# A change to a kernel

A Trainium2 kernel in Tile for eight cores. Each change is traced through the code before it is run; then its result is given, and at the end why.

## The inputs

From the reference program:

~~~python
D_MODEL = 2048
BATCH = 1
SEQ = 256
DEPTH = 2
N_MIXERS = 2
N_MOBA = (DEPTH + 1) // 2
N_RET = DEPTH // 2
MOBA_HEAD_DIM = 128
MOBA_HEADS = D_MODEL // MOBA_HEAD_DIM
MOBA_BLOCK = 256
MOBA_TOPK = 3
MOBA_Q_CHUNK = 32
ROPE_THETA = 10000.0
RET_HEADS = max(4, D_MODEL // 256)
RET_QK_DIM = D_MODEL // RET_HEADS
RET_V_DIM = 2 * D_MODEL // RET_HEADS
RET_CHUNK = 256
GN_EPS = 1e-5
FFN_DIM = 256 * ((8 * D_MODEL // 3 + 255) // 256)
CONV_WIDTH = 3
LN_EPS = 1e-5
DEEPNORM_ALPHA = (2 * DEPTH) ** 0.25
DEEPNORM_BETA = (8 * DEPTH) ** -0.25
PAD_MULT = math.lcm(MOBA_BLOCK, RET_CHUNK, MOBA_Q_CHUNK)
kernel_name = "moba_retnet_convffn_deepnorm_hybrid"
_drawn_inputs = setup_float32
def setup_float32(seed: int = 0) -> dict:
    key = jax.random.key(0)
    ks = jax.random.split(key, 14)
    D, F = D_MODEL, FFN_DIM
    nrm = lambda k, shape, scale: jax.random.normal(k, shape, jnp.float32) * scale
    return {
        "x": nrm(ks[0], (BATCH, SEQ, D), 1.0),
        "moba_wqkv": nrm(ks[1], (N_MOBA, D, 3 * D), D ** -0.5),
        "moba_wo": nrm(ks[2], (N_MOBA, D, D), D ** -0.5 * DEEPNORM_BETA),
        "ret_wq": nrm(ks[3], (N_RET, D, RET_HEADS * RET_QK_DIM), D ** -0.5),
        "ret_wk": nrm(ks[4], (N_RET, D, RET_HEADS * RET_QK_DIM), D ** -0.5),
        "ret_wv": nrm(ks[5], (N_RET, D, RET_HEADS * RET_V_DIM), D ** -0.5),
        "ret_wg": nrm(ks[6], (N_RET, D, RET_HEADS * RET_V_DIM), D ** -0.5),
        "ret_wo": nrm(ks[7], (N_RET, RET_HEADS * RET_V_DIM, D),
                      (RET_HEADS * RET_V_DIM) ** -0.5 * DEEPNORM_BETA),
        "ffn_w_in": nrm(ks[8], (DEPTH, D, 2 * F), D ** -0.5),
        "ffn_conv_w": nrm(ks[9], (DEPTH, CONV_WIDTH, 2 * F), CONV_WIDTH ** -0.5),
        "ffn_conv_b": nrm(ks[10], (DEPTH, 2 * F), 0.01),
        "ffn_w_out": nrm(ks[11], (DEPTH, F, D), F ** -0.5 * DEEPNORM_BETA),
        "ln_g": 1.0 + nrm(ks[12], (DEPTH, 2, D), 0.02),
        "ln_b": nrm(ks[13], (DEPTH, 2, D), 0.02),
    }
def setup_float32(seed=0):
    import zlib
    import numpy as np
    out = dict(_drawn_inputs(seed))
    spreads = {}
    factors = {'ffn_conv_b': 8.0}
    for name, (base, spread) in spreads.items():
        noise = np.random.default_rng([zlib.crc32(name.encode()), seed]).standard_normal(out[name].shape)
        drawn = base * np.exp(spread * noise) if base else spread * noise
        out[name] = __import__('jax').numpy.asarray(drawn.astype(out[name].dtype))
    for name, factor in factors.items():
        out[name] = (out[name] * factor).astype(out[name].dtype)
    return out
def setup_inputs():
    return {k: jnp.asarray(v).astype(jnp.bfloat16) for k, v in setup_float32(0).items()}
~~~

## The kernel

This version passes the check below.

~~~python
import numpy as np
from concourse import mybir
import concourse.bass as bass
BF = mybir.dt.bfloat16
F32 = mybir.dt.float32
ACTF = mybir.ActivationFunctionType
ALU = mybir.AluOpType
AX = mybir.AxisListType
GROUPS = [list(range(8))]
D = 2048
FFN = 5632
FC = FFN // 8
ALPHA = 4.0 ** 0.25
NEG = -1.0e30
def input_shard_spec():
    s = ("core_a", "core_b", "hbm")
    return {
        "moba_wo": (None, s, None),
        "ret_wq": (None, None, s),
        "ret_wk": (None, None, s),
        "ret_wv": (None, None, s),
        "ret_wg": (None, None, s),
        "ret_wo": (None, s, None),
        "ffn_w_out": (None, s, None),
    }
def _tables():
    pos = np.arange(256, dtype=np.float32)
    invm = np.float32(10000.0) ** (-np.arange(0, 128, 2, dtype=np.float32) / np.float32(128))
    am = (pos[:, None] * invm[None, :]).astype(np.float32).T
    cm, sm = np.cos(am), np.sin(am)
    cos_m = np.concatenate([cm, cm], 0)
    sin_m = np.concatenate([-sm, sm], 0)
    invr = np.float32(10000.0) ** (-np.arange(0, 256, 2, dtype=np.float32) / np.float32(256))
    ar = (pos[:, None] * invr[None, :]).astype(np.float32).T
    rope = np.stack([cos_m, sin_m, np.cos(ar), np.sin(ar)], 1).astype(np.float32)
    i = np.arange(128)
    mask = np.where(i[None, :] <= i[:, None], 0.0, NEG).astype(np.float32)
    blk = ((i[:, None] // 8) == (i[None, :] // 8)).astype(np.float32) / 2048.0
    ident = np.eye(128, dtype=np.float32)
    misc = np.stack([mask, blk, ident], 1).astype(np.float32)
    lg = np.log1p(-np.exp2(-5.0 - np.arange(8, dtype=np.float32))).astype(np.float32)
    n = np.arange(256, dtype=np.float32)
    m = np.arange(128, dtype=np.float32)
    diff = n[None, :] - m[:, None]
    dec = np.where(diff[None] >= 0, np.exp(np.maximum(diff, 0.0)[None] * lg[:, None, None]), 0.0)
    dec = (dec / 16.0).astype(np.float32).reshape(8 * 128, 256)
    return rope, misc, dec
def kernel(tc, ins, outs):
    nc = tc.nc
    x = ins["x"]
    out = outs[0]
    rope_np, misc_np, dec_np = _tables()
    rope_d = nc.inline_tensor(rope_np)
    misc_d = nc.inline_tensor(misc_np)
    dec_d = nc.inline_tensor(dec_np)
    pid = nc.sync.partition_id()
    sync_dep = mybir.DependencyInfo(mybir.DependencyClass.Sync, mybir.DependencyReason.DATA)
    from contextlib import ExitStack
    es = ExitStack()
    with es:
        cst = es.enter_context(tc.sbuf_pool(name="cst", bufs=1))
        wp = es.enter_context(tc.sbuf_pool(name="wp", bufs=1))
        wk = es.enter_context(tc.sbuf_pool(name="wk", bufs=2))
        ex = es.enter_context(tc.sbuf_pool(name="ex", bufs=2))
        ps1 = es.enter_context(tc.psum_pool(name="ps1", bufs=3))
        ps3 = es.enter_context(tc.psum_pool(name="ps3", bufs=3))
        psm = es.enter_context(tc.psum_pool(name="psm", bufs=2))
        chain = []
        def load(dst, src, depth=3, small=False):
            i = nc.sync.dma_start(out=dst, in_=src)
            if small:
                return i
            if len(chain) >= depth:
                tc.add_manual_dep(i.ins, chain[-depth].ins.name, sync_dep, reason="dma throttle")
            chain.append(i)
            return i
        xn = [ex.tile([128, D], BF, name=f"xn{h}", tag="b4", bufs=7) for h in range(2)]
        misc = cst.tile([128, 3, 128], F32, name="misc")
        rope = cst.tile([128, 4, 256], F32, name="rope")
        dec = cst.tile([128, 256], F32, name="dec")
        load(xn[0][:, 0:1024], x[0, 0:128, 0:1024])
        nc.scalar.dma_start(out=misc[:], in_=misc_d[:])
        load(xn[0][:, 1024:2048], x[0, 0:128, 1024:2048])
        def w4(name, tag="w4"):
            return wp.tile([128, 2048], BF, name=name, tag=tag, bufs=12 if tag == "w4" else 6)
        def load_rows(ap, name, rows, cols, dyn=None, tag="w4"):
            per = 2048 // cols
            tiles = []
            for k0 in range(0, rows // 128, per):
                t = w4(f"{name}{k0}", tag)
                tv = t[:].rearrange("p (k c) -> p k c", k=per)
                csl = slice(0, cols) if dyn is None else bass.ds(dyn, cols)
                load(tv, ap[k0 * 128:(k0 + per) * 128, csl].rearrange("(k p) c -> p k c", p=128))
                tiles.append(tv)
            def acc(k, c0, c1):
                return tiles[k // per][:, k % per, c0:c1]
            return acc
        wqkv = ins["moba_wqkv"][0]
        aq = load_rows(wqkv, "mq", D, 256, pid * 256)
        load(rope[:], rope_d[:])
        ak = load_rows(wqkv, "mk", D, 256, pid * 256 + 2048)
        load(xn[1][:], x[0, 128:256, :])
        av = load_rows(wqkv, "mv", D, 256, pid * 256 + 4096)
        awo = load_rows(ins["moba_wo"][0], "mo", 256, 2048)
        hown = []
        for h in range(2):
            t = cst.tile([128, 256], BF, name=f"xo{h}")
            load(t[:], x[0, bass.ds(pid * 16 + h * 128, 16), :].rearrange("t (c f) -> (t c) f", c=8), small=True)
            hown.append(t)
        lnt = {}
        def load_ln(i, j):
            for nm in ("g", "b"):
                t = cst.tile([128, 256], BF, name=f"ln{nm}{i}{j}", tag=f"ln{nm}", bufs=4)
                src = ins["ln_" + nm][i, j, :].rearrange("(c f) -> c f", c=8).unsqueeze(0).broadcast_to([16, 8, 256])
                load(t[:], src, small=True)
                lnt[(nm, i, j)] = t
        load_ln(0, 0)
        def load_conv(l):
            cw = ins["ffn_conv_w"][l]
            cb = ins["ffn_conv_b"][l]
            st = cst.tile([16, 4, 128], BF, name=f"cst{l}")
            for gi in range(2):
                o = pid * FC + gi * FFN
                load(st[gi * 5:gi * 5 + 5, 0:3, :], cw[:, bass.ds(o, 640)].rearrange("q (i c) -> i q c", i=5), small=True)
                load(st[gi * 5:gi * 5 + 5, 3, :], cb[bass.ds(o, 640)].rearrange("(i c) -> i c", i=5), small=True)
                load(st[10:11, 0:3, gi * 64:gi * 64 + 64], cw[:, bass.ds(o + 640, 64)].unsqueeze(0), small=True)
                load(st[10:11, 3, gi * 64:gi * 64 + 64], cb[bass.ds(o + 640, 64)].unsqueeze(0), small=True)
            return st
        cstage = [load_conv(0), None]
        SPL = [(0, 384), (384, 704)]
        def load_ffn(l):
            wi = ins["ffn_w_in"][l]
            tiles = {}
            for ci, (c0, c1) in enumerate(SPL):
                w = c1 - c0
                for kk in range(0, 16, 4):
                    for gi in range(2):
                        t = wp.tile([128, 4, w], BF, name=f"wi{l}_{ci}_{kk}_{gi}", tag=f"wi{ci}", bufs=8)
                        load(t[:], wi[kk * 128:(kk + 4) * 128, bass.ds(pid * FC + gi * FFN + c0, w)].rearrange("(k p) c -> p k c", p=128))
                        tiles[(ci, kk // 4, gi)] = t
            return tiles
        def load_wout(l):
            wo = ins["ffn_w_out"][l]
            ts = []
            for k in range(6):
                n = 128 if k < 5 else 64
                t = wp.tile([128, 2048], BF, name=f"wo{l}_{k}", tag="wo", bufs=6)
                load(t[0:n, :], wo[k * 128:k * 128 + n, :])
                ts.append(t)
            return ts
        wi0 = load_ffn(0)
        wo0 = load_wout(0)
        load_ln(0, 1)
        load(dec[:], dec_d[bass.ds(pid * 128, 128), :])
        rq = load_rows(ins["ret_wq"][0], "rq", D, 256)
        rk = load_rows(ins["ret_wk"][0], "rk", D, 256)
        rv = load_rows(ins["ret_wv"][0], "rv", D, 512)
        rg = load_rows(ins["ret_wg"][0], "rg", D, 512)
        load_ln(1, 0)
        cstage[1] = load_conv(1)
        load_ln(1, 1)
        wi1 = load_ffn(1)
        rwo = load_rows(ins["ret_wo"][0], "ro", 512, 2048, tag="wo")
        wo1 = load_wout(1)
        ident = cst.tile([128, 128], BF, name="ident")
        nc.vector.tensor_copy(ident[:], misc[:, 2, :])
        blk = misc[:, 1, :]
        mask = misc[:, 0, :]
        nhalf = cst.tile([128, 1], F32, name="nhalf")
        nc.gpsimd.memset(nhalf[:], -0.5)
        def conv_consts(l):
            p = psm.tile([128, 4, 16], BF, name="cps", tag="m")
            for q in range(4):
                nc.tensor.transpose(p[:, q, 0:11], cstage[l][0:11, q, :], ident[0:11, 0:11])
            t = cst.tile([128, 4, 16], F32, name=f"cw{l}")
            nc.vector.tensor_copy(t[:, :, 0:11], p[:, :, 0:11])
            return t
        xT = [ex.tile([128, 16, 128], BF, name=f"xT{h}", tag="b4", bufs=7) for h in range(2)]
        def make_xT(h):
            for g in range(0, 16, 8):
                p = psm.tile([128, 8, 128], BF, name="xtp", tag="m")
                for k in range(8):
                    nc.tensor.transpose(p[:, k, :], xn[h][:, (g + k) * 128:(g + k + 1) * 128], ident[:])
                nc.vector.tensor_copy(xT[h][:, g:g + 4, :], p[:, 0:4, :])
                nc.scalar.copy(xT[h][:, g + 4:g + 8, :], p[:, 4:8, :])
        def reduce_scatter(part):
            m = ex.tile([128, 256], BF, name="rsm")
            with tc.collective(replica_groups=GROUPS, shared_outs=[m[:]], shared_ins=[part[:]], sems=1) as cc:
                (r,) = cc.sems
                n = cc.remote_dma_broadcast_einops(
                    m[:], part[:], remote_sem=r, reduce="R (S t) (c f) -> S (t c) f", op=ALU.add,
                    sizes={"S": 8, "t": 16, "c": 8, "f": 256})
                cc.wait_inc(r, n, acquire=[m[:]], acquire_for_writing=[part[:]])
            return m
        def all_gather(src, dst, pat, sizes=None):
            with tc.collective(replica_groups=GROUPS, shared_outs=[dst], sems=1) as cc:
                (r,) = cc.sems
                n = cc.remote_dma_broadcast_einops(dst, src, remote_sem=r, repeat=pat, sizes=sizes)
                cc.wait_inc(r, n, acquire=[dst])
        def exchange(i, j, h, mode, box):
            m = reduce_scatter(box["part", h])
            yield
            y = wk.tile([128, 256], F32, name="lny")
            s = wk.tile([128, 2], F32, name="lns")
            nc.vector.scalar_tensor_tensor(y[:], hown[h][:], ALPHA, m[:], op0=ALU.mult, op1=ALU.add, accum_out=s[:, 0:1])
            sq = wk.tile([128, 256], BF, name="lnsq")
            nc.scalar.activation(sq[:], y[:], ACTF.Square, accum_out=s[:, 1:2])
            yield
            pst = psm.tile([128, 2], F32, name="lnps", tag="m")
            nc.tensor.matmul(pst[:], blk, s[:], start=True, stop=True)
            mv = wk.tile([128, 2], F32, name="lnmv")
            nc.vector.tensor_copy(mv[:], pst[:])
            t = wk.tile([128, 1], F32, name="lnt")
            nc.vector.tensor_tensor(t[:], mv[:, 0:1], mv[:, 0:1], op=ALU.mult)
            v = wk.tile([128, 1], F32, name="lnv")
            nc.vector.tensor_tensor(v[:], mv[:, 1:2], t[:], op=ALU.subtract)
            nc.vector.tensor_scalar(v[:], v[:], 0.0, 1e-5, op0=ALU.max, op1=ALU.add)
            rs = wk.tile([128, 1], F32, name="lnr")
            nc.gpsimd.tensor_tensor(rs[:], v[:], nhalf[:], op=ALU.pow)
            yield
            n1 = wk.tile([128, 256], F32, name="lnn")
            nc.vector.tensor_scalar(n1[:], y[:], mv[:, 0:1], rs[:], op0=ALU.subtract, op1=ALU.mult)
            nc.vector.tensor_tensor(n1[:], n1[:], lnt[("g", i, j)][:], op=ALU.mult)
            hb = wk.tile([128, 256], BF, name="lnhb")
            nc.vector.tensor_tensor(hb[:], n1[:], lnt[("b", i, j)][:], op=ALU.add)
            if mode == "out":
                dst = ex.tile([128, 2048], BF, name="fin", tag="b4", bufs=7)
                all_gather(hb[:], dst[:], "R (t c) f -> S (R t) (c f)", {"R": 8, "t": 16, "c": 8, "f": 256})
                nc.sync.dma_start(out=out[0, h * 128:(h + 1) * 128, :], in_=dst[:])
                return
            yield
            p = psm.tile([128, 2, 16, 8], BF, name="lntp", tag="m")
            for s2 in range(2):
                nc.tensor.transpose(p[:, s2].rearrange("p t c -> p (t c)"), hb[:, s2 * 128:(s2 + 1) * 128], ident[:])
            hs = wk.tile([128, 256], BF, name="lnhs")
            if mode == "k":
                ov = hs[:].rearrange("p (c s t) -> p s t c", c=8, s=2)
            else:
                ov = hs[:].rearrange("p (t c s) -> p s t c", c=8, s=2)
            nc.vector.tensor_copy(ov, p[:])
            dst = ex.tile([128, 8, 256], BF, name=f"hT{h}", tag="b4", bufs=7)
            all_gather(hs[:], dst[:], "R p f -> S p R f")
            ho = wk.tile([128, 256], F32, name=f"ho{h}")
            nc.gpsimd.tensor_tensor(ho[:], n1[:], lnt[("b", i, j)][:], op=ALU.add)
            hown[h] = ho
            box["hT", h] = (hT_k if mode == "k" else hT_t)(dst)
            yield
        def hT_k(dst):
            v = dst[:].rearrange("p r (k t) -> p r k t", k=16)
            return lambda k: v[:, :, k, :]
        def hT_t(dst):
            v = dst[:].rearrange("p r (t k) -> p (r t) k", k=16)
            return lambda k: v[:, :, k]
        def out_proj(h, lhs, rhs, ks, box):
            part = ex.tile([128, 2048], BF, name="part", tag="b4", bufs=7)
            for c in range(4):
                p = ps3.tile([128, 512], F32, name="p3")
                for k in ks:
                    nc.tensor.matmul(p[:], lhs(k), rhs(k, c * 512, (c + 1) * 512), start=(k == ks[0]), stop=(k == ks[-1]))
                if c % 2 == 0:
                    nc.scalar.copy(part[:, c * 512:(c + 1) * 512], p[:])
                else:
                    nc.vector.tensor_copy(part[:, c * 512:(c + 1) * 512], p[:])
                yield
            box["part", h] = part
        kv_state = {}
        def moba_qkv(h):
            pq = ps1.tile([128, 4, 128], F32, name="pqk", tag="s1")
            for ti in range(4):
                acc = (aq, ak)[ti // 2]
                o = (ti % 2) * 128
                for k in range(16):
                    nc.tensor.matmul(pq[:, ti, :], acc(k, o, o + 128), xT[h][:, k, :], start=(k == 0), stop=(k == 15))
                yield
            tsl = slice(h * 128, h * 128 + 128)
            cosb = rope[:, 0, tsl].unsqueeze(1).broadcast_to([128, 4, 128])
            sinb = rope[:, 1, tsl].unsqueeze(1).broadcast_to([128, 4, 128])
            sw = wk.tile([128, 4, 128], F32, name="mosw", tag="t2k", bufs=3)
            nc.scalar.copy(sw[0:64], pq[64:128])
            nc.scalar.copy(sw[64:128], pq[0:64])
            m1 = wk.tile([128, 4, 128], F32, name="mom1", tag="t2k", bufs=3)
            nc.vector.tensor_tensor(m1[:], pq[:], cosb, op=ALU.mult)
            nc.vector.tensor_tensor(sw[:], sw[:], sinb, op=ALU.mult)
            qk = cst.tile([128, 4, 128], BF, name=f"moqk{h}")
            nc.vector.tensor_tensor(qk[:], m1[:], sw[:], op=ALU.add)
            pv = ps1.tile([128, 256], F32, name="pv", tag="s1")
            for k in range(16):
                nc.tensor.matmul(pv[:], xT[h][:, k, :], av(k, 0, 256), start=(k == 0), stop=(k == 15))
            vt = cst.tile([128, 256], BF, name=f"mov{h}")
            nc.scalar.copy(vt[:], pv[:])
            kv_state[h] = (qk, vt)
            yield
        def moba_attn(h, box):
            nk = h + 1
            W = nk * 128
            qk = kv_state[h][0]
            p = psm.tile([128, 2, 2, 128], F32, name="scps", tag="m")
            for hd in range(2):
                for kb in range(nk):
                    nc.tensor.matmul(p[:, hd, kb, :], qk[:, hd, :], kv_state[kb][0][:, 2 + hd, :], start=True, stop=True)
            sc = wk.tile([128, 2, 2, 128], F32, name="sc", tag="t2k", bufs=3)
            mb = mask.unsqueeze(1).broadcast_to([128, 2, 128])
            if h == 1:
                nc.scalar.copy(sc[:, :, 0, :], p[:, :, 0, :])
            nc.vector.tensor_tensor(sc[:, :, h, :], p[:, :, h, :], mb, op=ALU.add)
            mx = wk.tile([128, 2], F32, name="mx")
            nc.vector.tensor_reduce(mx[:], sc[:, :, 0:nk, :], axis=AX.XY, op=ALU.max)
            sca = 128.0 ** -0.5
            nc.vector.tensor_scalar(mx[:], mx[:], -sca, None, op0=ALU.mult)
            pe = wk.tile([128, 2, 2, 128], BF, name="pexp", tag="t1k", bufs=6)
            rsum = wk.tile([128, 2], F32, name="rsum")
            for hd in range(2):
                nc.scalar.activation(pe[:, hd, 0:nk, :], sc[:, hd, 0:nk, :], ACTF.Exp, bias=mx[:, hd:hd + 1], scale=sca,
                                     accum_out=rsum[:, hd:hd + 1])
            nc.vector.reciprocal(rsum[:], rsum[:])
            for hd in range(2):
                nc.vector.tensor_scalar(pe[:, hd, 0:nk, :], pe[:, hd, 0:nk, :], rsum[:, hd:hd + 1], None, op0=ALU.mult)
            yield
            pt = psm.tile([128, 2, 2, 128], BF, name="ptp", tag="m")
            for hd in range(2):
                for kb in range(nk):
                    nc.tensor.transpose(pt[:, hd, kb, :], pe[:, hd, kb, :], ident[:])
            pts = wk.tile([128, 2, 2, 128], BF, name="pts", tag="t1k", bufs=6)
            nc.vector.tensor_copy(pts[:, :, 0:nk, :], pt[:, :, 0:nk, :])
            yield
            po = psm.tile([128, 2, 128], F32, name="po", tag="m")
            for hd in range(2):
                for kb in range(nk):
                    nc.tensor.matmul(po[:, hd, :], kv_state[kb][1][:, hd * 128:(hd + 1) * 128], pts[:, hd, kb, :],
                                     start=(kb == 0), stop=(kb == nk - 1))
            oT = wk.tile([128, 2, 128], BF, name="oT")
            nc.scalar.copy(oT[:], po[:])
            yield
            yield from out_proj(h, lambda k: oT[:, k, :], lambda k, a, b: awo(k, a, b), range(2), box)
        ubuf = {}
        def ffn(l, h, wi, wo, cw, box):
            hT = box["hT", h]
            if h == 0:
                ub = cst.tile([128, 11, 258], BF, name="ub", tag="ub")
                nc.gpsimd.memset(ub[:, :, 0:2], 0.0)
                ubuf[l] = ub
            ub = ubuf[l]
            t0 = 2 + h * 128
            hid = wk.tile([128, 6, 128], BF, name="hid")
            def lhs(gi, i, k):
                c0 = i * 128
                ci = 0 if c0 < 384 else 1
                c0 -= SPL[ci][0]
                n = min(128, SPL[ci][1] - SPL[ci][0] - c0)
                return wi[(ci, k // 4, gi)][:, k % 4, c0:c0 + n]
            def conv(ti, p):
                nc.scalar.copy(ub[:, ti, t0:t0 + 128], p[:])
                c2 = wk.tile([128, 128], F32, name="c2", bufs=3)
                nc.scalar.activation(c2[:], p[:], ACTF.Identity, bias=cw[:, 3, ti:ti + 1], scale=cw[:, 2, ti:ti + 1])
                c1 = wk.tile([128, 128], F32, name="c1", bufs=4)
                nc.vector.scalar_tensor_tensor(c1[:], ub[:, ti, t0 - 1:t0 + 127], cw[:, 1, ti:ti + 1], c2[:], op0=ALU.mult, op1=ALU.add)
                return c1
            def last(o, ti, c1, a, b):
                nc.vector.scalar_tensor_tensor(o, ub[a:b, ti, t0 - 2:t0 + 126], cw[a:b, 0, ti:ti + 1], c1[a:b, :], op0=ALU.mult, op1=ALU.add)
            def mixed():
                p = ps1.tile([128, 128], F32, name="pu", tag="s1")
                for gi in range(2):
                    for k in range(16):
                        nc.tensor.matmul(p[gi * 64:gi * 64 + 64, :], lhs(gi, 5, k), hT(k), start=(k == 0), stop=(k == 15))
                c1 = conv(10, p)
                cg = wk.tile([64, 128], BF, name="cg")
                cv = wk.tile([64, 128], BF, name="cv")
                last(cg[:], 10, c1, 0, 64)
                last(cv[:], 10, c1, 64, 128)
                gt = wk.tile([64, 128], BF, name="gt2")
                nc.scalar.activation(gt[:], cg[:], ACTF.Gelu_apprx_tanh)
                nc.vector.tensor_tensor(hid[0:64, 5, :], cv[:], gt[:], op=ALU.mult)
            for i in range(5):
                gt = None
                for gi in range(2):
                    p = ps1.tile([128, 128], F32, name="pu", tag="s1")
                    for k in range(16):
                        nc.tensor.matmul(p[:], lhs(gi, i, k), hT(k), start=(k == 0), stop=(k == 15))
                    ti = gi * 5 + i
                    c1 = conv(ti, p)
                    c0 = wk.tile([128, 128], BF, name="c0", bufs=4)
                    last(c0[:], ti, c1, 0, 128)
                    if gi == 0:
                        gt = wk.tile([128, 128], BF, name="gt", bufs=4)
                        nc.scalar.activation(gt[:], c0[:], ACTF.Gelu_apprx_tanh)
                    else:
                        nc.vector.tensor_tensor(hid[:, i, :], c0[:], gt[:], op=ALU.mult)
                    yield
                if i == 3:
                    mixed()
                    yield
            def lo(k):
                return hid[:, k, :] if k < 5 else hid[0:64, 5, :]
            def ro(k, a, b):
                return wo[k][:, a:b] if k < 5 else wo[k][0:64, a:b]
            yield from out_proj(h, lo, ro, [0, 1, 2, 3, 5, 4], box)
        rst = {}
        def retention(h, box):
            hT = box["hT", h]
            pq = ps1.tile([128, 2, 2, 128], F32, name="prq", tag="s1")
            for ti in range(4):
                acc = (rq, rk)[ti // 2]
                o = (ti % 2) * 128
                for k in range(16):
                    nc.tensor.matmul(pq[:, ti // 2, ti % 2, :], acc(k, o, o + 128), hT(k), start=(k == 0), stop=(k == 15))
                yield
            tsl = slice(h * 128, h * 128 + 128)
            m1 = wk.tile([128, 2, 2, 128], F32, name="mom1", tag="t2k", bufs=3)
            m2 = wk.tile([128, 2, 2, 128], F32, name="mosw", tag="t2k", bufs=3)
            m1f = m1[:].rearrange("p a b t -> p (a b) t")
            m2f = m2[:].rearrange("p a b t -> p (a b) t")
            pqf = pq[:].rearrange("p a b t -> p (a b) t")
            nc.vector.tensor_tensor(m1f, pqf, rope[:, 2, tsl].unsqueeze(1).broadcast_to([128, 4, 128]), op=ALU.mult)
            nc.vector.tensor_tensor(m2f, pqf, rope[:, 3, tsl].unsqueeze(1).broadcast_to([128, 4, 128]), op=ALU.mult)
            qk = cst.tile([128, 2, 2, 128], BF, name=f"rqk{h}")
            nc.vector.tensor_tensor(qk[:, :, 0, :], m1[:, :, 0, :], m2[:, :, 1, :], op=ALU.subtract)
            nc.vector.tensor_tensor(qk[:, :, 1, :], m2[:, :, 0, :], m1[:, :, 1, :], op=ALU.add)
            pv = ps1.tile([128, 512], F32, name="prv", tag="s1")
            for k in range(16):
                nc.tensor.matmul(pv[:], hT(k), rv(k, 0, 512), start=(k == 0), stop=(k == 15))
                if k % 4 == 3:
                    yield
            vt = cst.tile([128, 512], BF, name=f"rvt{h}")
            nc.scalar.copy(vt[:], pv[:])
            rst[h] = (qk, vt)
            pss = psm.tile([128, 2, 128], F32, name="rss", tag="m")
            for mb in range(h + 1):
                for d in range(2):
                    nc.tensor.matmul(pss[:, mb, :], rst[mb][0][:, 1, d, :], qk[:, 0, d, :], start=(d == 0), stop=(d == 1))
            sT = wk.tile([128, 2, 128], BF, name="sT")
            for mb in range(h + 1):
                o = (h - mb) * 128
                nc.vector.tensor_tensor(sT[:, mb, :], pss[:, mb, :], dec[:, o:o + 128], op=ALU.mult)
            py = psm.tile([128, 512], F32, name="py", tag="m")
            for mb in range(h + 1):
                nc.tensor.matmul(py[:], sT[:, mb, :], rst[mb][1][:], start=(mb == 0), stop=(mb == h))
            st = wk.tile([128, 6], F32, name="gst")
            nc.vector.bn_stats(st[:], py[:])
            mv = wk.tile([128, 2], F32, name="gmv")
            nc.vector.bn_aggr(mv[:], st[:])
            v = wk.tile([128, 1], F32, name="gv")
            nc.vector.tensor_scalar(v[:], mv[:, 1:2], 1e-5, None, op0=ALU.add)
            rs = wk.tile([128, 1], F32, name="gr")
            nc.gpsimd.tensor_tensor(rs[:], v[:], nhalf[:], op=ALU.pow)
            yn = wk.tile([128, 512], BF, name="yn", tag="t1k", bufs=6)
            nc.vector.tensor_scalar(yn[:], py[:], mv[:, 0:1], rs[:], op0=ALU.subtract, op1=ALU.mult)
            pg = ps1.tile([128, 512], F32, name="prg", tag="s1")
            for k in range(16):
                nc.tensor.matmul(pg[:], hT(k), rg(k, 0, 512), start=(k == 0), stop=(k == 15))
                if k % 4 == 3:
                    yield
            gate = wk.tile([128, 512], BF, name="gate", tag="t1k", bufs=6)
            nc.scalar.activation(gate[:], pg[:], ACTF.Silu)
            gy = wk.tile([128, 512], BF, name="gy", tag="t1k", bufs=6)
            nc.vector.tensor_tensor(gy[:], yn[:], gate[:], op=ALU.mult)
            yield
            pt = psm.tile([128, 4, 128], BF, name="gyp", tag="m")
            for e in range(4):
                nc.tensor.transpose(pt[:, e, :], gy[:, e * 128:(e + 1) * 128], ident[:])
            gyT = wk.tile([128, 4, 128], BF, name="gyT", tag="t1k", bufs=6)
            nc.vector.tensor_copy(gyT[:], pt[:])
            yield from out_proj(h, lambda k: gyT[:, k, :], lambda k, a, b: rwo(k, a, b), range(4), box)
        box = {}
        def steps(g, n):
            for _ in range(n):
                next(g, None)
        def weave(main, side, at):
            at = list(at)
            slot = 0
            for _ in main:
                while at and at[0] <= slot:
                    next(side, None)
                    at.pop(0)
                slot += 1
            for _ in side:
                pass
        E = mybir.EngineType
        with tc.manual_schedule(engines={E.PE, E.Activation, E.DVE, E.Pool}):
            make_xT(0)
            for _ in moba_qkv(0):
                pass
            make_xT(1)
            aA = moba_attn(0, box)
            qB = moba_qkv(1)
            next(aA)
            steps(qB, 3)
            next(aA)
            steps(qB, 1)
            next(aA)
            steps(qB, 9)
            for _ in aA:
                pass
            eA = exchange(0, 0, 0, "k", box)
            next(eA)
            cw0 = conv_consts(0)
            weave(moba_attn(1, box), eA, [4, 5, 6])
            eB = exchange(0, 0, 1, "k", box)
            next(eB)
            F = [5, 6, 8, 9]
            weave(ffn(0, 0, wi0, wo0, cw0, box), eB, F)
            eA = exchange(0, 1, 0, "t", box)
            next(eA)
            weave(ffn(0, 1, wi0, wo0, cw0, box), eA, F)
            eB = exchange(0, 1, 1, "t", box)
            next(eB)
            cw1 = conv_consts(1)
            weave(retention(0, box), eB, F)
            eA = exchange(1, 0, 0, "k", box)
            next(eA)
            weave(retention(1, box), eA, F)
            eB = exchange(1, 0, 1, "k", box)
            next(eB)
            weave(ffn(1, 0, wi1, wo1, cw1, box), eB, F)
            eA = exchange(1, 1, 0, "out", box)
            next(eA)
            weave(ffn(1, 1, wi1, wo1, cw1, box), eA, F)
            for _ in exchange(1, 1, 1, "out", box):
                pass
~~~

## The check

Each version is built for the chip and then run in the instruction-level simulator with its race detector on. The run must end, and the outputs must be finite and agree with the reference within bounds. A version can fail by a data race, a semaphore race, a deadlock, NaN or inf, wrong values, a read of memory that it has not written, or a refusal by the build. The simulator fills memory that was never written with NaN and refuses most reads of bytes that still belong to an earlier tile. Tile gives a tile its slot at its first write; tiles of one tag take their slots in the order in which the code first writes them, while other ready work may be reordered; a deadlock over slots is found when the kernel is built.

## Change 1, to the kernel above

~~~diff
--- before.py
+++ after.py
@@ -66,7 +66,8 @@
         ps3 = es.enter_context(tc.psum_pool(name="ps3", bufs=3))
         psm = es.enter_context(tc.psum_pool(name="psm", bufs=2))
         chain = []
-        def load(dst, src, depth=3, small=False):
+        def load(dst, src, small=False):
+            depth = 4
             i = nc.sync.dma_start(out=dst, in_=src)
             if small:
                 return i
@@ -90,17 +91,25 @@
                 t = w4(f"{name}{k0}", tag)
                 tv = t[:].rearrange("p (k c) -> p k c", k=per)
                 csl = slice(0, cols) if dyn is None else bass.ds(dyn, cols)
-                load(tv, ap[k0 * 128:(k0 + per) * 128, csl].rearrange("(k p) c -> p k c", p=128))
+                if per > 1:
+                    hp = per // 2
+                    for j in range(2):
+                        r0 = (k0 + j * hp) * 128
+                        load(tv[:, j * hp:(j + 1) * hp, :], ap[r0:r0 + hp * 128, csl].rearrange("(k p) c -> p k c", p=128))
+                else:
+                    for j in range(2):
+                        load(tv[:, 0, j * 1024:(j + 1) * 1024], ap[k0 * 128:(k0 + 1) * 128, j * 1024:(j + 1) * 1024])
                 tiles.append(tv)
             def acc(k, c0, c1):
                 return tiles[k // per][:, k % per, c0:c1]
             return acc
         wqkv = ins["moba_wqkv"][0]
         aq = load_rows(wqkv, "mq", D, 256, pid * 256)
-        load(rope[:], rope_d[:])
+        nc.scalar.dma_start(out=rope[:, 0:2, :], in_=rope_d[:, 0:2, :])
         ak = load_rows(wqkv, "mk", D, 256, pid * 256 + 2048)
-        load(xn[1][:], x[0, 128:256, :])
         av = load_rows(wqkv, "mv", D, 256, pid * 256 + 4096)
+        load(xn[1][:, 0:1024], x[0, 128:256, 0:1024])
+        load(xn[1][:, 1024:2048], x[0, 128:256, 1024:2048])
         awo = load_rows(ins["moba_wo"][0], "mo", 256, 2048)
         hown = []
         for h in range(2):
@@ -145,13 +154,15 @@
             for k in range(6):
                 n = 128 if k < 5 else 64
                 t = wp.tile([128, 2048], BF, name=f"wo{l}_{k}", tag="wo", bufs=6)
-                load(t[0:n, :], wo[k * 128:k * 128 + n, :])
+                for j in range(2):
+                    load(t[0:n, j * 1024:(j + 1) * 1024], wo[k * 128:k * 128 + n, j * 1024:(j + 1) * 1024])
                 ts.append(t)
             return ts
         wi0 = load_ffn(0)
         wo0 = load_wout(0)
         load_ln(0, 1)
-        load(dec[:], dec_d[bass.ds(pid * 128, 128), :])
+        load(rope[:, 2:4, :], rope_d[:, 2:4, :])
+        load(dec[:], dec_d[bass.ds(pid * 128, 128), :], small=True)
         rq = load_rows(ins["ret_wq"][0], "rq", D, 256)
         rk = load_rows(ins["ret_wk"][0], "rk", D, 256)
         rv = load_rows(ins["ret_wv"][0], "rv", D, 512)
@@ -197,53 +208,74 @@
                 (r,) = cc.sems
                 n = cc.remote_dma_broadcast_einops(dst, src, remote_sem=r, repeat=pat, sizes=sizes)
                 cc.wait_inc(r, n, acquire=[dst])
+        zst = []
+        for zi in range(2):
+            z = cst.tile([128, 64], F32, name=f"zst{zi}")
+            nc.gpsimd.memset(z[:], 0.0)
+            zst.append(z)
+        INV = 1.0 / 2048.0
         def exchange(i, j, h, mode, box):
             m = reduce_scatter(box["part", h])
             yield
-            y = wk.tile([128, 256], F32, name="lny")
-            s = wk.tile([128, 2], F32, name="lns")
-            nc.vector.scalar_tensor_tensor(y[:], hown[h][:], ALPHA, m[:], op0=ALU.mult, op1=ALU.add, accum_out=s[:, 0:1])
-            sq = wk.tile([128, 256], BF, name="lnsq")
-            nc.scalar.activation(sq[:], y[:], ACTF.Square, accum_out=s[:, 1:2])
-            yield
-            pst = psm.tile([128, 2], F32, name="lnps", tag="m")
-            nc.tensor.matmul(pst[:], blk, s[:], start=True, stop=True)
-            mv = wk.tile([128, 2], F32, name="lnmv")
-            nc.vector.tensor_copy(mv[:], pst[:])
-            t = wk.tile([128, 1], F32, name="lnt")
-            nc.vector.tensor_tensor(t[:], mv[:, 0:1], mv[:, 0:1], op=ALU.mult)
-            v = wk.tile([128, 1], F32, name="lnv")
-            nc.vector.tensor_tensor(v[:], mv[:, 1:2], t[:], op=ALU.subtract)
-            nc.vector.tensor_scalar(v[:], v[:], 0.0, 1e-5, op0=ALU.max, op1=ALU.add)
-            rs = wk.tile([128, 1], F32, name="lnr")
-            nc.gpsimd.tensor_tensor(rs[:], v[:], nhalf[:], op=ALU.pow)
-            yield
-            n1 = wk.tile([128, 256], F32, name="lnn")
-            nc.vector.tensor_scalar(n1[:], y[:], mv[:, 0:1], rs[:], op0=ALU.subtract, op1=ALU.mult)
-            nc.vector.tensor_tensor(n1[:], n1[:], lnt[("g", i, j)][:], op=ALU.mult)
-            hb = wk.tile([128, 256], BF, name="lnhb")
-            nc.vector.tensor_tensor(hb[:], n1[:], lnt[("b", i, j)][:], op=ALU.add)
             if mode == "out":
                 dst = ex.tile([128, 2048], BF, name="fin", tag="b4", bufs=7)
-                all_gather(hb[:], dst[:], "R (t c) f -> S (R t) (c f)", {"R": 8, "t": 16, "c": 8, "f": 256})
+                pat, sizes = "R (t c) f -> S (R t) (c f)", {"R": 8, "t": 16, "c": 8, "f": 256}
+            else:
+                dst = ex.tile([128, 8, 256], BF, name=f"hT{h}", tag="b4", bufs=7)
+                pat, sizes = "R p f -> S p R f", None
+            with tc.collective(replica_groups=GROUPS, shared_outs=[dst[:]], sems=1) as cc:
+                (r,) = cc.sems
+                z = zst[h]
+                y = wk.tile([128, 256], F32, name="lny")
+                nc.vector.scalar_tensor_tensor(y[:], hown[h][:], ALPHA, m[:], op0=ALU.mult, op1=ALU.add, accum_out=z[:, 0:1])
+                sq = wk.tile([128, 256], BF, name="lnsq")
+                nc.scalar.activation(sq[:], y[:], ACTF.Square, accum_out=z[:, 32:33])
+                zt = wk.tile([128, 64], F32, name="lnzt")
+                nc.vector.transpose(zt[:], z[:])
+                rr = wk.tile([128, 8], F32, name="lnrr")
+                nc.vector.tensor_reduce(rr[:], zt[:].rearrange("p (a b) -> p a b", b=8), axis=AX.X, op=ALU.add)
+                e = wk.tile([128, 2, 4, 8], F32, name="lne")
+                mn = wk.tile([128, 4], F32, name="lnmn")
+                nc.vector.tensor_scalar(mn[:], rr[:, 0:4], INV, None, op0=ALU.mult)
+                t = wk.tile([128, 4], F32, name="lnt")
+                nc.vector.tensor_tensor(t[:], mn[:], mn[:], op=ALU.mult)
+                v = wk.tile([128, 4], F32, name="lnv")
+                nc.vector.scalar_tensor_tensor(v[:], rr[:, 4:8], INV, t[:], op0=ALU.mult, op1=ALU.subtract)
+                nc.vector.tensor_scalar(v[:], v[:], 0.0, 1e-5, op0=ALU.max, op1=ALU.add)
+                rs = wk.tile([128, 4], F32, name="lnr")
+                nc.gpsimd.tensor_tensor(rs[:], v[:], nhalf[:].broadcast_to([128, 4]), op=ALU.pow)
+                nc.vector.tensor_copy(e[:, 0], mn[:].unsqueeze(2).broadcast_to([128, 4, 8]))
+                yield
+                nc.vector.tensor_copy(e[:, 1], rs[:].unsqueeze(2).broadcast_to([128, 4, 8]))
+                et = wk.tile([128, 64], F32, name="lnet")
+                nc.vector.transpose(et[:], e[:].rearrange("p a b c -> p (a b c)"))
+                n1 = wk.tile([128, 256], F32, name="lnn")
+                nc.vector.scalar_tensor_tensor(n1[:], y[:], et[:, 0:1], lnt[("g", i, j)][:], op0=ALU.subtract, op1=ALU.mult)
+                hb = wk.tile([128, 256], BF, name="lnhb")
+                nc.vector.scalar_tensor_tensor(hb[:], n1[:], et[:, 32:33], lnt[("b", i, j)][:], op0=ALU.mult, op1=ALU.add)
+                if mode == "out":
+                    src = hb
+                else:
+                    yield
+                    p = psm.tile([128, 2, 16, 8], BF, name="lntp", tag="m")
+                    for s2 in range(2):
+                        nc.tensor.transpose(p[:, s2].rearrange("p t c -> p (t c)"), hb[:, s2 * 128:(s2 + 1) * 128], ident[:])
+                    src = wk.tile([128, 256], BF, name="lnhs")
+                    if mode == "k":
+                        ov = src[:].rearrange("p (c s t) -> p s t c", c=8, s=2)
+                    else:
+                        ov = src[:].rearrange("p (t c s) -> p s t c", c=8, s=2)
+                    nc.vector.tensor_copy(ov, p[:])
+                n = cc.remote_dma_broadcast_einops(dst[:], src[:], remote_sem=r, repeat=pat, sizes=sizes)
+                cc.wait_inc(r, n, acquire=[dst[:]])
+            if mode == "out":
                 nc.sync.dma_start(out=out[0, h * 128:(h + 1) * 128, :], in_=dst[:])
                 return
-            yield
-            p = psm.tile([128, 2, 16, 8], BF, name="lntp", tag="m")
-            for s2 in range(2):
-                nc.tensor.transpose(p[:, s2].rearrange("p t c -> p (t c)"), hb[:, s2 * 128:(s2 + 1) * 128], ident[:])
-            hs = wk.tile([128, 256], BF, name="lnhs")
-            if mode == "k":
-                ov = hs[:].rearrange("p (c s t) -> p s t c", c=8, s=2)
-            else:
-                ov = hs[:].rearrange("p (t c s) -> p s t c", c=8, s=2)
-            nc.vector.tensor_copy(ov, p[:])
-            dst = ex.tile([128, 8, 256], BF, name=f"hT{h}", tag="b4", bufs=7)
-            all_gather(hs[:], dst[:], "R p f -> S p R f")
+            box["hT", h] = (hT_k if mode == "k" else hT_t)(dst)
+            yield
             ho = wk.tile([128, 256], F32, name=f"ho{h}")
-            nc.gpsimd.tensor_tensor(ho[:], n1[:], lnt[("b", i, j)][:], op=ALU.add)
+            nc.vector.scalar_tensor_tensor(ho[:], n1[:], et[:, 32:33], lnt[("b", i, j)][:], op0=ALU.mult, op1=ALU.add)
             hown[h] = ho
-            box["hT", h] = (hT_k if mode == "k" else hT_t)(dst)
             yield
         def hT_k(dst):
             v = dst[:].rearrange("p r (k t) -> p r k t", k=16)
@@ -253,14 +285,26 @@
             return lambda k: v[:, :, k]
         def out_proj(h, lhs, rhs, ks, box):
             part = ex.tile([128, 2048], BF, name="part", tag="b4", bufs=7)
-            for c in range(4):
-                p = ps3.tile([128, 512], F32, name="p3")
-                for k in ks:
-                    nc.tensor.matmul(p[:], lhs(k), rhs(k, c * 512, (c + 1) * 512), start=(k == ks[0]), stop=(k == ks[-1]))
+            ps = [ps3.tile([128, 512], F32, name="p3") for _ in range(2)]
+            def mm(c, p, k):
+                nc.tensor.matmul(p[:], lhs(k), rhs(k, c * 512, (c + 1) * 512), start=(k == ks[0]), stop=(k == ks[-1]))
+            def evac(c, p):
                 if c % 2 == 0:
                     nc.scalar.copy(part[:, c * 512:(c + 1) * 512], p[:])
                 else:
                     nc.vector.tensor_copy(part[:, c * 512:(c + 1) * 512], p[:])
+            for c in range(2):
+                for k in ks[:-1]:
+                    mm(c, ps[c], k)
+                yield
+            for c in range(2):
+                mm(c, ps[c], ks[-1])
+                evac(c, ps[c])
+            for c in range(2, 4):
+                p = ps3.tile([128, 512], F32, name="p3")
+                for k in ks:
+                    mm(c, p, k)
+                evac(c, p)
                 yield
             box["part", h] = part
         kv_state = {}
@@ -331,7 +375,7 @@
             oT = wk.tile([128, 2, 128], BF, name="oT")
             nc.scalar.copy(oT[:], po[:])
             yield
-            yield from out_proj(h, lambda k: oT[:, k, :], lambda k, a, b: awo(k, a, b), range(2), box)
+            yield from out_proj(h, lambda k: oT[:, k, :], lambda k, a, b: awo(k, a, b), [0, 1], box)
         ubuf = {}
         def ffn(l, h, wi, wo, cw, box):
             hT = box["hT", h]
@@ -416,14 +460,12 @@
             nc.vector.tensor_tensor(qk[:, :, 0, :], m1[:, :, 0, :], m2[:, :, 1, :], op=ALU.subtract)
             nc.vector.tensor_tensor(qk[:, :, 1, :], m2[:, :, 0, :], m1[:, :, 1, :], op=ALU.add)
             pv = ps1.tile([128, 512], F32, name="prv", tag="s1")
-            for k in range(16):
-                nc.tensor.matmul(pv[:], hT(k), rv(k, 0, 512), start=(k == 0), stop=(k == 15))
+            for k in range(12):
+                nc.tensor.matmul(pv[:], hT(k), rv(k, 0, 512), start=(k == 0), stop=False)
                 if k % 4 == 3:
                     yield
-            vt = cst.tile([128, 512], BF, name=f"rvt{h}")
-            nc.scalar.copy(vt[:], pv[:])
-            rst[h] = (qk, vt)
             pss = psm.tile([128, 2, 128], F32, name="rss", tag="m")
+            rst[h] = [qk, None]
             for mb in range(h + 1):
                 for d in range(2):
                     nc.tensor.matmul(pss[:, mb, :], rst[mb][0][:, 1, d, :], qk[:, 0, d, :], start=(d == 0), stop=(d == 1))
@@ -431,6 +473,22 @@
             for mb in range(h + 1):
                 o = (h - mb) * 128
                 nc.vector.tensor_tensor(sT[:, mb, :], pss[:, mb, :], dec[:, o:o + 128], op=ALU.mult)
+            for k in range(12, 16):
+                nc.tensor.matmul(pv[:], hT(k), rv(k, 0, 512), start=False, stop=(k == 15))
+            vt = cst.tile([128, 512], BF, name=f"rvt{h}")
+            nc.scalar.copy(vt[:], pv[:])
+            rst[h][1] = vt
+            yield
+            gates = []
+            def gmm(e):
+                pg = ps1.tile([128, 128], F32, name="prg", tag="s1")
+                for k in range(16):
+                    nc.tensor.matmul(pg[:], hT(k), rg(k, e * 128, e * 128 + 128), start=(k == 0), stop=(k == 15))
+                gate = wk.tile([128, 128], BF, name="gate", bufs=4)
+                nc.scalar.activation(gate[:], pg[:], ACTF.Silu)
+                gates.append(gate)
+            gmm(0)
+            yield
             py = psm.tile([128, 512], F32, name="py", tag="m")
             for mb in range(h + 1):
                 nc.tensor.matmul(py[:], sT[:, mb, :], rst[mb][1][:], start=(mb == 0), stop=(mb == h))
@@ -444,22 +502,31 @@
             nc.gpsimd.tensor_tensor(rs[:], v[:], nhalf[:], op=ALU.pow)
             yn = wk.tile([128, 512], BF, name="yn", tag="t1k", bufs=6)
             nc.vector.tensor_scalar(yn[:], py[:], mv[:, 0:1], rs[:], op0=ALU.subtract, op1=ALU.mult)
-            pg = ps1.tile([128, 512], F32, name="prg", tag="s1")
-            for k in range(16):
-                nc.tensor.matmul(pg[:], hT(k), rg(k, 0, 512), start=(k == 0), stop=(k == 15))
-                if k % 4 == 3:
-                    yield
-            gate = wk.tile([128, 512], BF, name="gate", tag="t1k", bufs=6)
-            nc.scalar.activation(gate[:], pg[:], ACTF.Silu)
-            gy = wk.tile([128, 512], BF, name="gy", tag="t1k", bufs=6)
-            nc.vector.tensor_tensor(gy[:], yn[:], gate[:], op=ALU.mult)
-            yield
-            pt = psm.tile([128, 4, 128], BF, name="gyp", tag="m")
-            for e in range(4):
-                nc.tensor.transpose(pt[:, e, :], gy[:, e * 128:(e + 1) * 128], ident[:])
             gyT = wk.tile([128, 4, 128], BF, name="gyT", tag="t1k", bufs=6)
-            nc.vector.tensor_copy(gyT[:], pt[:])
-            yield from out_proj(h, lambda k: gyT[:, k, :], lambda k, a, b: rwo(k, a, b), range(4), box)
+            gys = []
+            def gmul(e):
+                gy = wk.tile([128, 128], BF, name="gy", bufs=4)
+                nc.vector.tensor_tensor(gy[:], yn[:, e * 128:(e + 1) * 128], gates[e][:], op=ALU.mult)
+                gys.append(gy)
+            def gtr(e):
+                pt = psm.tile([128, 128], BF, name="gyp", tag="m")
+                nc.tensor.transpose(pt[:], gys[e][:], ident[:])
+                nc.scalar.copy(gyT[:, e, :], pt[:])
+            gmm(1)
+            yield
+            gmm(2)
+            gmul(0)
+            gmul(1)
+            yield
+            gtr(0)
+            gmm(3)
+            gmul(2)
+            gmul(3)
+            gtr(1)
+            gtr(2)
+            yield
+            gtr(3)
+            yield from out_proj(h, lambda k: gyT[:, k, :], lambda k, a, b: rwo(k, a, b), [0, 1, 2, 3], box)
         box = {}
         def steps(g, n):
             for _ in range(n):
@@ -493,10 +560,10 @@
             eA = exchange(0, 0, 0, "k", box)
             next(eA)
             cw0 = conv_consts(0)
-            weave(moba_attn(1, box), eA, [4, 5, 6])
+            weave(moba_attn(1, box), eA, [5, 6, 6])
             eB = exchange(0, 0, 1, "k", box)
             next(eB)
-            F = [5, 6, 8, 9]
+            F = [4, 5, 8, 9]
             weave(ffn(0, 0, wi0, wo0, cw0, box), eB, F)
             eA = exchange(0, 1, 0, "t", box)
             next(eA)
@@ -504,10 +571,10 @@
             eB = exchange(0, 1, 1, "t", box)
             next(eB)
             cw1 = conv_consts(1)
-            weave(retention(0, box), eB, F)
+            weave(retention(0, box), eB, [5, 6, 8, 9])
             eA = exchange(1, 0, 0, "k", box)
             next(eA)
-            weave(retention(1, box), eA, F)
+            weave(retention(1, box), eA, [5, 6, 8, 9])
             eB = exchange(1, 0, 1, "k", box)
             next(eB)
             weave(ffn(1, 0, wi1, wo1, cw1, box), eB, F)
~~~

### Trace

1. The hunks in order.
 - `load`: depth fixed at 4.
 - `load_rows`, `load_wout`: each tile filled by two DMAs.
 - `rope`: loaded in two parts, planes 0:2 on the scalar queue and 2:4 late on sync. `xn[1]` moves after `av`, in two halves. `dec` becomes small.
 - New `zst0`, `zst1` in `cst`, 64 F32 each.
 - `exchange`: the matmul with `blk` gives way to two 32x32 transposes. New `wk` tags are `lnzt`, `lnrr`, `lne`, `lnmn`, `lnet`; `lnt`, `lnv`, `lnr` widen to 4. The gather collective opens early, with yields inside, and `ho` moves after `box["hT", h]` and a yield.
 - `out_proj`: two open `p3` groups, last k deferred.
 - `retention`: `pv` split 12 + 4, the gate computed in four 128-column pieces. `gate` and `gy` leave tag `t1k` for own tags with `bufs=4`; `gyT` is filled in pieces.
 - `weave` positions change.

2. Loads. With cols 256, per = 8 and hp = 4: j = 0 covers rows k0*128 to +512 and tv[:, 0:4]; j = 1 covers the next 512 rows and tv[:, 4:8]. For `ret_wv`, per = 4 and hp = 2. For cols 2048, per = 1, and the two halves cover columns 0:1024 and 1024:2048 of `tv[:, 0, ...]`. Each tile is covered exactly. `load_wout` for k = 5 writes rows 0:64, and `ro` reads `wo[k][0:64, a:b]`. No caller passes `depth`.

3. Is `rope` whole before it is read? `moba_qkv` reads planes 0 and 1, written by `rope[:, 0:2, :]`; `retention` reads planes 2 and 3, written by `load(rope[:, 2:4, :], ...)`. Tile orders each read behind its DMA. The sync load sits before `rq`, so no retention weight is queued in front of it. Closed.

4. The statistics. `z` is zeroed whole; the `accum_out` targets are columns 0 and 32. The Trainium skill's VectorE page says that a DVE transpose works in 32x32 blocks, so zt[32a, i] = z[32a+i, 0] and zt[32a, 32+i] = z[32a+i, 32]. Reducing groups of 8 gives rr[32a, 0:4], the sums of four tokens, and rr[32a, 4:8], their squares. A token holds 8 partitions (`t c` with c = 8), so the groups agree. Other rows have sum 0, variance 1e-5 and rs about 316: finite. `e` is written in both planes before the second transpose, and et[32a+i, 0] = e[32a, 0, i//8, i%8], the mean; column 32 is rs. The INV factor replaces the 1/2048 of `blk`. Values agree.

5. Operands. `nhalf[:].broadcast_to([128, 4])` is an SBUF read on Pool. All two-input VectorE instructions here start at partition 0, so the quadrant hang does not arise. No Pool instruction touches PSUM.

6. Yields of `exchange`: one after `reduce_scatter`, one before `e[:, 1]`, one before the PE transposes, one after `box["hT", h]`, one after `hown[h] = ho`. For `moba_attn(1)` the slots are 0 to 6 (three yields plus four in `out_proj`): at [5, 6, 6] the side advances at 5 and twice at 6, setting `box["hT", 0]`. The closing `for _ in side` then writes `ho`. With four positions the fourth advance sets `hown[h]`. Does another collective open while this one is suspended? `weave` drains its side before the next `reduce_scatter` is traced, so none does. How the builder treats the main instructions traced inside the `with` is not printed.

7. `out_proj`, ks = [0, 1, 2, 3, 5, 4]: c = 0 and 1 accumulate 0, 1, 2, 3, 5 into two tiles, then k = 4 with `stop`. These are separate banks of `ps3`, so one group's `first_mm` clear leaves the other intact. Banks stay 3 + 3 + 2 = 8. Four `p3` tiles rotate through three slots; c = 3 reuses the slot of c = 0, evacuated by `evac(0, ...)` earlier in the text. hid piece 5 is written by `mixed()` at i == 3, before use. Closed.

8. `retention`. `pv` stays open over the `pss` matmuls; `pv` is in `ps1` and `pss` in `psm`, so bits are not shared. `rst[h] = [qk, None]` gets `vt` before `py` reads `rst[mb][1]`. `gmul(0)` follows `gmm(0)` and `yn`; `gtr(3)` precedes `out_proj`, so all of `gyT` is written. The `psm` order is pss, py, gyp four times, with `lntp` between them; each has an evacuation needing only earlier work. No cycle shows.

9. Space. Do the new tags fit? They are added to memory rather than taken from `t1k`, which keeps `bufs=6`. Bytes per partition, padded to 32, starting with the old kernel.
 - `cst`: misc 1536, rope 4096, dec 1024, xo 1024, ln 4096, conv stage 2048, ident 256, nhalf 32, cw 512, moqk 2048, mov 1024, ub 5696, rqk 2048, rvt 2048: 27488.
 - `wp`: w4 12*4096 = 49152, wo 24576, wi0 24576, wi1 20480: 118784.
 - `ex`: b4 28672, rsm 1024: 29696.
 - `wk`: lny 2048, lnsq 1024, lnn 2048, lnhb 1024, lnhs 1024, ho0 and ho1 4096, t2k 6144, mx and rsum 128, t1k 6144, oT 1024, hid 3072, c2 1536, c1 2048, cg, cv and gt2 1536, c0 and gt 2048, sT 1024, the four g statistics 256: 36224. The five small ln tags add 320: 36544.
 - Old total: 212512.

10. The limit. The Trainium skill's SBUF page gives 224 KiB active less 16 KiB of descriptor scratch, about 208 KiB, which is 212992 bytes. The old kernel fits with 480 bytes left, consistent with its passing.

11. The growth. zst 512; lnzt, lne and lnet 512 each, 1536; lnrr and lnmn 128; gate 4*256 = 1024; gy 1024: 4224 added. `lns` and `lnmv` leave, 128 removed; the widened lnt, lnv and lnr stay in their 32-byte padding. Net +4096, so 216608 bytes against 212992: 3616 over. Does anything printed shrink to pay for it? No `bufs` falls, `t1k` stays at 6, and `misc` still holds the `blk` plane. The suspicion stands.

12. Could live ranges save it? Pools are all opened at the start through `es.enter_context` and stay open to the end, so no pool gives its range to another, and a tag holds its `bufs` slots. The reserve would have to be about 4 KiB smaller than stated for the kernel to fit.

13. Weighing. Data flow, statistics, accumulation groups and schedule close by the lines cited. The collective held open over yields is a lesser uncertainty. The space excess comes first, at the build and on every schedule, with the "about" in the 208 KiB figure as the remaining doubt. The forecast is a refusal by the build for lack of SBUF.

Verdict before the run: the build refuses it (chance of passing: 30 in 100).

### Result

The version was refused by the build.

~~~text
ValueError: Not enough space for pool "ex" with 29 kb per partition, max_allocated=0 in MemoryType.SB. There was 25.3125 kb per partition left
Pool allocated at kernel.py:72
~~~

## Trying a fix

Steps 9 to 11 found this: the added `wk` and `cst` tiles squeeze `ex`, opened last. The message's 29 kb is step 9's 29696 bytes; 25.3125 kb is 25920 left. At least 3776 bytes must return, and `t1k` kept slots for the departed `gate` and `gy`.

~~~diff
--- before.py
+++ after.py
@@ -227,5 +227,5 @@
                 (r,) = cc.sems
                 z = zst[h]
-                y = wk.tile([128, 256], F32, name="lny")
+                y = wk.tile([128, 256], F32, name="lny", bufs=1)
                 nc.vector.scalar_tensor_tensor(y[:], hown[h][:], ALPHA, m[:], op0=ALU.mult, op1=ALU.add, accum_out=z[:, 0:1])
                 sq = wk.tile([128, 256], BF, name="lnsq")
@@ -250,5 +250,5 @@
                 et = wk.tile([128, 64], F32, name="lnet")
                 nc.vector.transpose(et[:], e[:].rearrange("p a b c -> p (a b c)"))
-                n1 = wk.tile([128, 256], F32, name="lnn")
+                n1 = wk.tile([128, 256], F32, name="lnn", bufs=1)
                 nc.vector.scalar_tensor_tensor(n1[:], y[:], et[:, 0:1], lnt[("g", i, j)][:], op0=ALU.subtract, op1=ALU.mult)
                 hb = wk.tile([128, 256], BF, name="lnhb")
@@ -352,5 +352,5 @@
             sca = 128.0 ** -0.5
             nc.vector.tensor_scalar(mx[:], mx[:], -sca, None, op0=ALU.mult)
-            pe = wk.tile([128, 2, 2, 128], BF, name="pexp", tag="t1k", bufs=6)
+            pe = wk.tile([128, 2, 2, 128], BF, name="pexp", tag="t1k", bufs=4)
             rsum = wk.tile([128, 2], F32, name="rsum")
             for hd in range(2):
@@ -365,5 +365,5 @@
                 for kb in range(nk):
                     nc.tensor.transpose(pt[:, hd, kb, :], pe[:, hd, kb, :], ident[:])
-            pts = wk.tile([128, 2, 2, 128], BF, name="pts", tag="t1k", bufs=6)
+            pts = wk.tile([128, 2, 2, 128], BF, name="pts", tag="t1k", bufs=4)
             nc.vector.tensor_copy(pts[:, :, 0:nk, :], pt[:, :, 0:nk, :])
             yield
@@ -501,7 +501,7 @@
             rs = wk.tile([128, 1], F32, name="gr")
             nc.gpsimd.tensor_tensor(rs[:], v[:], nhalf[:], op=ALU.pow)
-            yn = wk.tile([128, 512], BF, name="yn", tag="t1k", bufs=6)
+            yn = wk.tile([128, 512], BF, name="yn", tag="t1k", bufs=4)
             nc.vector.tensor_scalar(yn[:], py[:], mv[:, 0:1], rs[:], op0=ALU.subtract, op1=ALU.mult)
-            gyT = wk.tile([128, 4, 128], BF, name="gyT", tag="t1k", bufs=6)
+            gyT = wk.tile([128, 4, 128], BF, name="gyT", tag="t1k", bufs=4)
             gys = []
             def gmul(e):
~~~

Two `t1k` slots return 2048 bytes, and one slot each of `lny` and `lnn` 2048 more, so 30016 bytes are left for the 29696 of `ex`. Each attention or retention call needs two `t1k` tiles, and each exchange finishes with `y` and `n1` before the next writes them, so no slot cycle shows. The unrun risk is the gather collective held open over yields, which the space error hid. Chance of passing: 77 in 100.

The patched version passed the check.

The run confirms that the pools now fit and that four `t1k` slots and one each of `lny` and `lnn` suffice; it was not run on a chip. The patch cures the fault for the check, giving up spare slots. "`ex`, opened last" holds for SBUF pools only: `ps1`, `ps3` and `psm` follow. The unused `blk` plane of `misc` could return 512 more bytes.

## Why change 1 failed

The deciding rule is that every SBUF pool is entered at the start and stays open, so each holds its slots times padded bytes per tag to the end, and the pool entered last gets what remains. Before the change 30016 bytes remained for `ex`, 320 more than it takes; the net growth of 4096 in `cst` and `wk` used up that margin.

On a chip. The build refuses this version, so no program exists and nothing reaches a chip.

The trace in hindsight. The forecast was right, and for the real cause. Step 10, "fits with 480 bytes left", is off: the message implies 320. Step 11, "3616 over", is off: the message gives 3776. Both rest on 212992 bytes. The trace's sum for `cst`, `wp` and `wk` after the change, 186912, plus the 25920 left makes 212832, which is 160 less; no printed tile accounts for that difference. Step 5, "All two-input VectorE instructions here start at partition 0", does not hold for the whole kernel: `last(cv[:], 10, c1, 64, 128)` reads `ub` and `c1` from partition 64. Both inputs start in the same quadrant, so that call is not of the kind that can hang. The result settles the doubt of step 12 about the reserve. The patched version keeps the collective that step 6 left open, held over its yields, and it passes.

To carry over. When a change gives tiles new tags or moves them out of a shared tag in a kernel already near the SBUF limit, add up slots times padded bytes per tag, and check that the growth fits in the bytes left, or that a lower `bufs` or a smaller or dropped tile pays for the excess.
